# A change to a kernel

A Trainium2 kernel in Tile for eight cores. Each change is traced through the code before it is run; then its result is given, and at the end why.

## The inputs

From the reference program:

~~~python
D_MODEL = 1024
BATCH = 1
SEQ = 1024
DEPTH = 2
CHUNK = 64
N_A = max(1, DEPTH // 2)
N_B = DEPTH - N_A
GDN_HEADS = 8
GDN_HEAD_DIM = 128
GDN_WIDTH = GDN_HEADS * GDN_HEAD_DIM
CONV_WIDTH = 4
SB_HEADS = 16
SB_HEAD_DIM = 64
SB_WIDTH = SB_HEADS * SB_HEAD_DIM
Q_BLOCK = 128
EPS = 1e-6
kernel_name = "yoco_gdn_stickbreaking_trunk"
_drawn_inputs = setup_float32
def setup_float32(seed: int = 0) -> dict:
    key = jax.random.key(0)
    ks = jax.random.split(key, 24)
    D = D_MODEL
    nrm = lambda k, shape, s: jax.random.normal(k, shape, jnp.float32) * s
    dt = jnp.exp(jax.random.uniform(ks[8], (N_A, GDN_HEADS), minval=np.log(1e-3), maxval=np.log(1e-1)))
    return {
        "x": nrm(ks[0], (BATCH, SEQ, D), 1.0),
        "c": nrm(ks[1], (BATCH, D), 1.0),
        "norm_g": 1.0 + nrm(ks[2], (DEPTH, D), 0.02),
        "w_ada": nrm(ks[3], (DEPTH, D, 3 * D), 0.5 * D ** -0.5),
        "b_ada": nrm(ks[4], (DEPTH, 3 * D), 0.02),
        "w_in_a": nrm(ks[5], (N_A, D, 4 * GDN_WIDTH + 2 * GDN_HEADS), D ** -0.5),
        "conv_w_a": nrm(ks[6], (N_A, CONV_WIDTH, 3 * GDN_WIDTH), CONV_WIDTH ** -0.5),
        "a_log_a": jnp.log(jax.random.uniform(ks[7], (N_A, GDN_HEADS), minval=1.0, maxval=16.0)),
        "dt_bias_a": dt + jnp.log(-jnp.expm1(-dt)),
        "o_gain_a": 1.0 + nrm(ks[9], (N_A, GDN_HEAD_DIM), 0.02),
        "w_out_a": nrm(ks[10], (N_A, GDN_WIDTH, D), GDN_WIDTH ** -0.5),
        "kv_norm_g": 1.0 + nrm(ks[11], (D,), 0.02),
        "w_ada_kv": nrm(ks[12], (D, 2 * D), 0.5 * D ** -0.5),
        "b_ada_kv": nrm(ks[13], (2 * D,), 0.02),
        "w_kv": nrm(ks[14], (D, 2 * SB_WIDTH), D ** -0.5),
        "k_gain": 1.0 + nrm(ks[15], (SB_HEAD_DIM,), 0.02),
        "w_in_b": nrm(ks[16], (N_B, D, 2 * SB_WIDTH), D ** -0.5),
        "q_gain_b": 1.0 + nrm(ks[17], (N_B, SB_HEAD_DIM), 0.02),
        "w_out_b": nrm(ks[18], (N_B, SB_WIDTH, D), SB_WIDTH ** -0.5),
    }
def setup_float32(seed=0):
    import zlib
    import numpy as np
    out = dict(_drawn_inputs(seed))
    spreads = {}
    factors = {'norm_g': 7.725,
     'b_ada': 2.929,
     'o_gain_a': 8.0,
     'kv_norm_g': 8.0,
     'b_ada_kv': 8.0,
     'k_gain': 8.0,
     'q_gain_b': 8.0}
    for name, (base, spread) in spreads.items():
        noise = np.random.default_rng([zlib.crc32(name.encode()), seed]).standard_normal(out[name].shape)
        drawn = base * np.exp(spread * noise) if base else spread * noise
        out[name] = __import__('jax').numpy.asarray(drawn.astype(out[name].dtype))
    for name, factor in factors.items():
        out[name] = (out[name] * factor).astype(out[name].dtype)
    return out
def setup_inputs():
    return {k: jnp.asarray(v).astype(jnp.bfloat16) for k, v in setup_float32(0).items()}
~~~

## The kernel

This version passes the check below. Parts that the changes do not touch are left out, as marked.

~~~python
from concourse import mybir
import concourse.bass as bass
from concourse.libnrt import get_dma_mask_from_physical
from concourse.replica_groups import PhysicalAddress, logical_to_physical_core_id
ACT = mybir.ActivationFunctionType
OP = mybir.AluOpType
AX = mybir.AxisListType
ET_ = mybir.EngineType
BF = mybir.dt.bfloat16
HF = mybir.dt.float16
F32 = mybir.dt.float32
G8 = [list(range(8))]
AXES = ("core_a", "core_b", "hbm")
def input_shard_spec():
    return {
        "w_ada": (None, None, AXES),
        "w_ada_kv": (None, AXES),
        "a_log_a": (None, AXES),
        "dt_bias_a": (None, AXES),
    }
def kernel(tc, ins, outs):
    nc = tc.nc
    with tc.manual_schedule(engines={ET_.PE, ET_.SP}):
        body(tc, nc, ins, outs)
def phys_of(arm, rank):
    chip = arm.logical - arm.logical % 8
    return logical_to_physical_core_id(chip + rank, arm.node_id_4, trn_type="TRN2")
def to_root(arm, rank):
    return PhysicalAddress.from_phys(phys_of(arm, rank), node_id=arm.node_id_4)
def engines_of(arm, rank):
    return get_dma_mask_from_physical(int(arm) % 128, phys_of(arm, rank))
def arrivals(arm):
    here = phys_of(arm, 0)
    return sum(bin(get_dma_mask_from_physical(phys_of(arm, r), here)).count("1") for r in range(8))
def run_interleaved(main, fill, n=1):
    for _ in main:
        for _ in range(n):
            next(fill, None)
    for _ in fill:
        pass
def body(tc, nc, ins, outs):
    V, S, P, T, Y = nc.vector, nc.scalar, nc.gpsimd, nc.tensor, nc.sync
    out = outs[0]
    pools = {}
    def open_pool(name, **kw):
        cm = tc.sbuf_pool(name=name, **kw)
        pools[name] = cm
        return cm.__enter__()
    def close_pool(name):
        pools.pop(name).__exit__(None, None, None)
    sb = open_pool("sb", bufs=1)
    wk = open_pool("wk", bufs=2)
    pp_cm = tc.psum_pool(name="ps", bufs=8)
    pp = pp_cm.__enter__()
    pa = open_pool("pa", bufs=1)
    def bank(dt=F32, n=None):
        return pp.tile([128, n or (512 if dt == F32 else 1024)], dt, name="b", tag="b")
    def t_(shape, dt, name, tag=None, pool=None, at=None):
        if at is None:
            return (pool or sb).tile(shape, dt, name=name, tag=tag or name)
        return pa.tile(shape, dt, name=name, tag=tag or name, offset=at)
    def flat(ap):
        return ap.rearrange("p a b -> p (a b)")
    def after(ins_, dep, reason):
        tc.add_manual_dep(ins_.ins, dep.ins.name, mybir.DependencyInfo(mybir.DependencyClass.Sync, mybir.DependencyReason.DATA), reason=reason)
    O_X = 0
    O_H = O_X + 16384
    O_W = O_H + 16384
    O_A0 = O_W + 8256
    O_PRE = O_A0 + 6144
    O_ACT = O_PRE + 6336
    O_DG = O_ACT + 6144
    O_ET = O_DG + 3072
    O_M1 = O_ET + 4096
    O_STG = O_M1 + 10240
    O_G0 = O_STG + 6144
    O_TH = O_G0 + 2048
    x = ins["x"]
    def rows(ap):
        return ap.rearrange("(a b) -> a b", b=128)
    start = tc.manual_schedule(engines={ET_.PE, ET_.SP, ET_.Pool, ET_.DVE, ET_.Activation})
    start.__enter__()
    RC = t_([8, 128], BF, "RC", at=O_PRE + 4096)
    Y.dma_start(out=RC[:], in_=rows(ins["c"][0, :]))
    wada_src = ins["w_ada"].rearrange("l (k p) c -> p k l c", p=128)
    wada0 = t_([128, 8, 384], BF, "wada0", at=O_A0)
    Y.dma_start(out=wada0[:], in_=wada_src[:, :, 0, :])
    R0 = t_([32, 128], BF, "R0", at=O_PRE + 4352)
    Y.dma_start(out=R0[0:24, :], in_=rows(ins["b_ada"][0, :]))
    Y.dma_start(out=R0[24:32, :], in_=rows(ins["norm_g"][0, :]))
    pid = Y.partition_id()
    xown = t_([128, 1024], BF, "xown")
    Y.dma_start(out=xown[:], in_=x[0, bass.ds(pid * 128, 128), :])
    xt = [t_([128, 1024], BF, f"x{i}", at=O_X + 2048 * i) for i in range(8)]
    def load_x(i):
        return Y.dma_start(out=xt[i][:], in_=x[0, 128 * i : 128 * i + 128, :])
    for i in range(4):
        load_x(i)
    zer = t_([128, 512], BF, "zer", at=O_PRE + 2048 * 3)
    V.memset(zer[:], 0.0)
    def warm(n, w=512, src=None):
        wb = bank()
        z = zer if src is None else src
        for _ in range(n):
            T.matmul(wb[:, 0:w], lhsT=z[:, 0:128], rhs=z[:, 0:w], start=True, stop=True)
    mod0 = t_([128, 8, 4], F32, "mod0")
    cc0 = tc.collective(replica_groups=G8, shared_outs=[mod0[:]], sems=1)
    cc = cc0.__enter__()
    warm(6)
    idn = t_([128, 128], BF, "idn")
    P.memset(idn[:], 0.0)
    P.affine_select(out=idn[:], in_=idn[:], pattern=[[-1, 128]], compare_op=OP.not_equal, fill=1.0, base=0, channel_multiplier=1)
    idh = t_([128, 128], HF, "idh")
    V.tensor_copy(idh[:], idn[:])
    mhalf = t_([128, 16], F32, "mhalf")
    P.memset(mhalf[:], -0.5)
    ones = t_([128, 128], BF, "ones")
    P.memset(ones[:], 1.0)
    U = t_([128, 128], BF, "U")
    P.affine_select(out=U[:], in_=ones[:], pattern=[[1, 128]], compare_op=OP.is_ge, fill=0.0, base=0, channel_multiplier=-1)
    NU = t_([128, 128], BF, "NU")
    P.tensor_scalar(NU[:], U[:], -1.0, None, OP.mult)
    SU = t_([128, 128], HF, "SU")
    P.affine_select(out=SU[:], in_=ones[:], pattern=[[1, 128]], compare_op=OP.is_ge, fill=0.0, base=-1, channel_multiplier=-1)
    z1 = wk.tile([128, 128], BF, name="dgt", tag="dgt", bufs=4)
# ... lines 126 to 131 left out
    def make_mask(b_):
        m = wk.tile([128, 64], HF, name="mw", tag="mw")
        n2 = 64 // b_
        P.memset(m[:], 1.0)
        mv = m[:].rearrange("p (g j) -> p g j", j=b_)
        P.affine_select(out=mv, in_=mv, pattern=[[-2 * b_, n2], [0, b_]], compare_op=OP.is_ge, fill=0.0, base=-b_, channel_multiplier=1)
        P.affine_select(out=mv, in_=mv, pattern=[[2 * b_, n2], [0, b_]], compare_op=OP.is_ge, fill=0.0, base=2 * b_ - 1, channel_multiplier=-1)
        m4 = t_([128, 256], HF, f"mm{b_}")
        P.tensor_copy(m4[:].rearrange("p (a b) -> p a b", a=4), m[:].unsqueeze(1).to_broadcast([128, 4, 64]))
        masks[b_] = m4
    rc = bank(BF)
    T.transpose(rc[:, 0:8], RC[:], idn[0:8, 0:8])
    thc = t_([128, 8], F32, "thc")
    S.activation(thc[:], rc[:, 0:8], ACT.Tanh, scale=0.5)
    ca = t_([128, 8], HF, "ca")
    V.scalar_tensor_tensor(ca[:], thc[:], 1.0, rc[:, 0:8], OP.add, OP.mult)
    warm(8)
    mp = bank()
    for j in range(3):
        for k in range(8):
            T.matmul(mp[:, j : j + 1], lhsT=wada0[:, k, 128 * j : 128 * j + 128], rhs=ca[:, k : k + 1], start=(k == 0), stop=(k == 7))
    LV = (1, 2, 4, 8, 16, 32, 64)
    ev = t_([128, 7], F32, "ev")
    for l, b_ in enumerate(LV):
        V.reduce_sum(ev[:, l : l + 1], idn[:].rearrange("p (g h j) -> p g h j", h=2, j=b_)[:, :, 0, :], AX.XY)
    Ys = [t_([128, 4, 128], HF, f"Y{h}") for h in range(2)]
    for h in range(2):
        V.memset(Ys[h][:], 0.0)
    dt32 = t_([128, 2], F32, "dt32")
    xs = [t_([128, 1024], HF, f"xs{i}", at=O_STG + 2048 * i if i < 3 else O_M1 + 2048 * (i - 3)) for i in range(8)]
    def rsqrt_(o, i_, scale):
        n = i_.shape[1]
        P.tensor_scalar(o, i_, scale, 1e-6, OP.mult, OP.add)
        P.tensor_tensor(o, o, mhalf[:, 0:n], OP.pow)
    mod0s = t_([128, 4], F32, "mod0s")
    ssx = t_([128, 3], F32, "ssx")
    jx = [t_([128, 512], BF, f"jx{i}", at=O_PRE + 1024 * i) for i in range(2)]
    S.activation(jx[0][:], xown[:, 0:512], ACT.Square, accum_out=ssx[:, 0:1])
    V.scalar_tensor_tensor(jx[1][:], xown[:, 512:1024], 1.0, xown[:, 512:1024], OP.mult, OP.mult, accum_out=ssx[:, 1:2])
    rs_op = P.tensor_tensor(ssx[:, 2:3], ssx[:, 0:1], ssx[:, 1:2], OP.add)
    rsqrt_(mod0s[:, 3:4], ssx[:, 2:3], 1.0 / 1024)
    V.tensor_scalar(mod0s[:, 0:3], mp[:, 0:3], 0.5, None, OP.mult)
    (r,) = cc.sems
    cc.remote_dma_broadcast_einops(mod0[:], mod0s[:], remote_sem=r, repeat="R p f -> S p R f")
    cc.wait_inc(r, 16, acquire=[mod0[:]])
    cc0.__exit__(None, None, None)
    trig0 = cc.last_trigger
    def behind(d, dep=None):
        after(d, trig0 if dep is None else dep, "behind a send")
    for i in range(4, 8):
        behind(load_x(i), rs_op)
    wz = t_([128, 8, 130], BF, "wz", at=O_W)
    wq3 = [t_([128, 8, 128], BF, f"wq{q}", at=O_W + 2112 + 2048 * q) for q in range(3)]
    wina = ins["w_in_a"][0, :, :].rearrange("(k p) c -> p k c", p=128)
    RCW = t_([12, 128], BF, "RCW")
    cw = ins["conv_w_a"][0, :, :]
    for qi in (1, 0, 2):
        behind(Y.dma_start(out=RCW[4 * qi : 4 * qi + 4, :], in_=cw[:, bass.ds(pid * 128 + 1024 * qi, 128)]))
    dtf = t_([128, 2], BF, "sc2")
    behind(Y.dma_start(out=dtf[:, 0:1], in_=ins["a_log_a"][0:1, 0:1].to_broadcast([128, 1])))
    behind(Y.dma_start(out=dtf[:, 1:2], in_=ins["dt_bias_a"][0:1, 0:1].to_broadcast([128, 1])))
    for j in range(2):
        behind(Y.dma_start(out=wz[:, :, 128 + j : 129 + j], in_=wina[:, :, bass.ds(pid + 4096 + 8 * j, 1)]))
    behind(Y.dma_start(out=wz[:, :, 0:128], in_=wina[:, :, bass.ds(pid * 128 + 3072, 128)]))
    for q in (1, 0, 2):
        behind(Y.dma_start(out=wq3[q][:], in_=wina[:, :, bass.ds(pid * 128 + 1024 * q, 128)]))
    rp0 = bank(BF)
    T.transpose(rp0[:, 0:32], R0[:], idn[0:32, 0:32])
    RT0 = t_([128, 32], F32, "RT0")
    V.tensor_copy(RT0[:], rp0[:, 0:32])
    warm(4)
    rsx = mod0[:, :, 3]
    m0 = t_([128, 24], F32, "m0")
    sc0 = t_([128, 8], F32, "sc0")
    def scale_x(i, eng):
        if eng is S:
            S.activation(xs[i][:], xt[i][:], ACT.Copy, scale=mod0[:, i, 3:4])
            return
        eng.tensor_scalar(xs[i][:], xt[i][:], mod0[:, i, 3:4], None, OP.mult)
    for b_ in LV:
        make_mask(b_)
    scale_x(0, V)
    scale_x(1, S)
    scale_x(2, V)
    V.tensor_tensor(m0[:].rearrange("p (r j) -> p r j", j=3), mod0[:, :, 0:3], RT0[:, 0:24].rearrange("p (r j) -> p r j", j=3), OP.add)
    V.scalar_tensor_tensor(sc0[:], m0[:, 8:16], 1.0, RT0[:, 24:32], OP.add, OP.mult)
    scale_x(4, V)
    scale_x(3, S)
    hT = [[t_([128, 512], HF, f"hT{k}_{hh}", at=O_H + 8192 * hh + 1024 * k) for k in range(8)] for hh in range(2)]
    def trans_x(hh):
        bs = [bank(HF) for _ in range(4)]
        for i in range(4):
            for k in range(8):
                c0 = 512 * (k % 2) + 128 * i
                T.transpose(bs[k // 2][:, c0 : c0 + 128], xs[4 * hh + i][:, 128 * k : 128 * k + 128], idh[:])
            if hh == 0:
                warm(1)
        return bs
    def evac_x(hh, b, g, eng):
        for k in (2 * g, 2 * g + 1):
            src = b[:, 512 * (k % 2) : 512 * (k % 2) + 512]
            if eng is S:
                S.activation(hT[hh][k][:], src, ACT.Identity, scale=sc0[:, k : k + 1], bias=m0[:, k : k + 1])
            else:
                V.tensor_scalar(hT[hh][k][:], src, sc0[:, k : k + 1], m0[:, k : k + 1], OP.mult, OP.add)
    bx0 = trans_x(0)
    evac_x(0, bx0[0], 0, S)
# ... lines 239 to 247 left out
    RTC = t_([128, 12], F32, "RTC")
# ... lines 249 to 254 left out
    evac_x(1, bx1[1], 1, V)
    evac_x(1, bx1[2], 2, V)
    R = t_([64, 128], BF, "R")
    P.memset(R[:], 0.0)
    behind(Y.dma_start(out=R[0:24, :], in_=rows(ins["b_ada"][1, :])))
    behind(Y.dma_start(out=R[24:40, :], in_=rows(ins["b_ada_kv"])))
    behind(Y.dma_start(out=R[40:48, :], in_=rows(ins["norm_g"][1, :])))
    behind(Y.dma_start(out=R[48:56, :], in_=rows(ins["kv_norm_g"])))
    for j in range(2):
        behind(Y.dma_start(out=R[56:57, 64 * j : 64 * j + 64], in_=ins["k_gain"].rearrange("(o a) -> o a", o=1)))
        behind(Y.dma_start(out=R[57:58, 64 * j : 64 * j + 64], in_=ins["q_gain_b"][0:1, :]))
    behind(Y.dma_start(out=R[58:59, :], in_=ins["o_gain_a"][0:1, :]))
    wada1 = t_([128, 8, 384], BF, "wada1", at=O_M1)
    behind(Y.dma_start(out=wada1[:], in_=wada_src[:, :, 1, :]))
    wadk = t_([128, 8, 256], BF, "wadk", at=O_M1 + 6144)
    behind(Y.dma_start(out=wadk[:], in_=ins["w_ada_kv"].rearrange("(k p) c -> p k c", p=128)))
    dcv = [t_([128, 4, 128], HF, f"dcv{q}", at=O_DG + 1024 * q) for q in range(3)]
    def taps(q):
        for j in range(4):
            P.tensor_scalar(dcv[q][:, j, :], idn[:], RTC[:, 4 * q + j : 4 * q + j + 1], None, OP.mult)
    taps(1)
    gates = [t_([128, 1024], HF, "gate0", at=O_G0), t_([128, 1024], HF, "gate1", at=O_ET)]
    def gate_gen(gi, mm, eng):
        for hh in range(2):
            b = bank()
            for i in range(4):
                k = 4 * hh + i
                dgt = wk.tile([128, 128], HF, name="dgt", tag="dgt", bufs=4)
                eng.tensor_scalar(dgt[:], idn[:], mm[:, 16 + k : 17 + k], None, OP.mult)
                T.matmul(b[:, 128 * i : 128 * i + 128], lhsT=ones[:], rhs=dgt[:], start=True, stop=True)
            S.copy(gates[gi][:, 512 * hh : 512 * hh + 512], b[:])
            yield
    Xs, XTs = [], []
    for h in range(2):
        for nm, l in (("X", Xs), ("XT", XTs)):
            t = t_([128, 4, 128], HF, f"{nm}s{h}", at=O_X + 12288 + 2048 * (nm == "X") + 1024 * h)
            V.tensor_copy(t[:], idh[:].unsqueeze(1).to_broadcast([128, 4, 128]))
            l.append(t)
    pre = [[t_([128, 515], HF, f"pre{qi}_{hh}", at=O_PRE + 1056 * (3 * hh + qi)) for qi in range(3)] for hh in range(2)]
    act = [[t_([128, 512], HF, f"act{qi}_{hh}", at=O_ACT + 1024 * (3 * hh + qi)) for qi in range(3)] for hh in range(2)]
    for q in range(3):
        V.memset(pre[0][q][:, 0:3], 0.0)
    zs = t_([128, 8, 128], HF, "zs", at=O_A0 + 4096)
    zab = t_([128, 8, 2], F32, "zab")
    zbanks = {}
    def th_tile(n=512):
        return wk.tile([128, n], F32, name="th", tag="th")
    def zab_proj(hh):
        for i2 in range(2):
            b = bank()
            for i in range(2):
                c0 = 128 * (2 * i2 + i)
                for k in range(8):
                    T.matmul(b[:, 130 * i : 130 * i + 130], lhsT=hT[hh][k][:, c0 : c0 + 128], rhs=wz[:, k, :], start=(k == 0), stop=(k == 7))
            b3 = b[:, 0:260].rearrange("p (a c) -> p a c", c=130)
            t0 = 4 * hh + 2 * i2
            V.tensor_copy(zab[:, t0 : t0 + 2, :], b3[:, :, 128:130])
            zbanks[t0] = b3
    def zsilu(t0):
        b3 = zbanks.pop(t0)[:, :, 0:128]
        th = th_tile(256)
        t3 = th[:].rearrange("p (a c) -> p a c", a=2)
        S.activation(t3, b3, ACT.Tanh, scale=0.5)
        V.scalar_tensor_tensor(zs[:, t0 : t0 + 2, :], t3, 1.0, b3, OP.add, OP.mult)
    def proj(hh, qi, eng):
        b = bank()
        for k in range(8):
            T.matmul(b[:], lhsT=wq3[qi][:, k, :], rhs=hT[hh][k][:], start=(k == 0), stop=(k == 7))
            if k % 2 == 1:
                yield
        (S.copy if eng is S else V.tensor_copy)(pre[hh][qi][:, 3:515], b[:])
        if hh == 0:
            P.tensor_copy(pre[1][qi][:, 0:3], pre[0][qi][:, 512:515])
    def conv(hh, qi):
        b = bank()
        for j in range(4):
            T.matmul(b[:], lhsT=dcv[qi][:, j, :], rhs=pre[hh][qi][:, j : j + 512], start=(j == 0), stop=(j == 3))
            if j % 2 == 1:
                yield
        th = th_tile()
        S.activation(th[:], b[:], ACT.Tanh, scale=0.5)
        yield
        V.scalar_tensor_tensor(act[hh][qi][:], th[:], 1.0, b[:], OP.add, OP.mult)
    def run(g):
        for _ in g:
            pass
# ... lines 341 to 347 left out
    zab_proj(1)
    S.activation(ya[:], zab[:, :, 1], ACT.Softplus, bias=dt32[:, 1:2])
    ghi = t_([128, 8], BF, "ghi")
    V.tensor_scalar(ghi[:], ya[:], ea[:, 0:1], None, OP.mult)
    glo = t_([128, 8], BF, "glo")
    V.scalar_tensor_tensor(glo[:], ya[:], ea[:, 0:1], ghi[:], OP.mult, OP.subtract)
    S.activation(beta[:], zab[:, :, 0], ACT.Tanh, scale=0.5)
    P.tensor_scalar(beta[:], beta[:], 0.5, 0.5, OP.mult, OP.add)
    k1 = proj(1, 1, V)
    run(k1)
    k0c = conv(0, 1)
    run(k0c)
    b = bank()
    T.matmul(b[:, 0:8], lhsT=U[:], rhs=ghi[:], start=True, stop=False)
    T.matmul(b[:, 0:8], lhsT=U[:], rhs=glo[:], start=False, stop=True)
    T.matmul(b[:, 8:16], lhsT=ones[:], rhs=ghi[:], start=True, stop=False)
    T.matmul(b[:, 8:16], lhsT=ones[:], rhs=glo[:], start=False, stop=True)
    eg2 = t_([128, 16], F32, "eg2")
    S.activation(eg2[:], b[:, 0:16], ACT.Exp, scale=-1.0)
    eg, egl = eg2[:, 0:8], eg2[:, 8:16]
    gc = t_([128, 8], F32, "gc")
# ... lines 369 to 372 left out
    ET = [t_([128, 4, 128], HF, f"ET{h}", at=O_ET + 1024 * h) for h in range(2)]
    ETs = [t_([128, 4, 128], HF, f"ETs{h}", at=O_ET + 2048 + 1024 * h) for h in range(2)]
    def decay(h):
        b = bank()
        for i in range(4):
            n = 4 * h + i
            o = b[:, 128 * i : 128 * i + 128]
            hi, lo = ghi[:, n : n + 1].to_broadcast([128, 128]), glo[:, n : n + 1].to_broadcast([128, 128])
            T.matmul(o, lhsT=hi, rhs=U[:], start=True, stop=False)
            T.matmul(o, lhsT=lo, rhs=U[:], start=False, stop=False)
            T.matmul(o, lhsT=NU[:], rhs=hi, start=False, stop=False)
            T.matmul(o, lhsT=NU[:], rhs=lo, start=False, stop=False)
            T.matmul(o, lhsT=idn[:], rhs=mpos[:], start=False, stop=True)
        S.activation(flat(ET[h][:]), b[:], ACT.Exp, scale=-1.0)
        V.tensor_tensor(ETs[h][:], ET[h][:], SU[:].unsqueeze(1).to_broadcast([128, 4, 128]), OP.mult)
    decay(0)
    next(gg, None)
# ... lines 390 to 402 left out
    HT = {}
# ... lines 404 to 406 left out
    for j, nm in enumerate(("u", "wn", "MT", "QT", "og")):
        HT[nm] = [t_([128, 4, 128], HF, f"{nm}{h}", at=O_H + 2048 * j + 1024 * h) for h in range(2)]
    Sb = [t_([128, 128], HF, f"Sb{n}", at=O_A0 + 2048 + 256 * n) for n in range(8)]
    ogT = t_([128, 8, 128], HF, "ogT", at=O_PRE)
# ... lines 411 to 413 left out
    RT = t_([128, 64], F32, "RT")
    def bc(ap, n=4):
        return ap.unsqueeze(2).to_broadcast([128, n, 128])
    def v4(b):
        return b[:, 0:512].rearrange("p (a b) -> p a b", a=4)
    def sumsq(h, qi, eng):
        a_ = act[h][qi]
        sq = wk.tile([128, 512], HF, name="sq", tag="sq")
        eng.tensor_tensor(sq[:], a_[:], a_[:], OP.mult)
        b = bank(n=8)
        for i in range(4):
            T.matmul(b[:, i : i + 1], lhsT=sq[:, 128 * i : 128 * i + 128], rhs=ones[:, 0:1], start=True, stop=True)
        o = 8 * (qi == 0) + 4 * h
        V.tensor_scalar(ss[:, o : o + 4], b[:, 0:4], 4e-6, None, OP.add)
# ... lines 428 to 444 left out
    def trans4(a_):
        b = bank(HF, n=512)
        for i in range(4):
            T.transpose(b[:, 128 * i : 128 * i + 128], a_[:, 128 * i : 128 * i + 128], idh[:])
        return v4(b)
    def scale4(dst, src, sc, h):
        for i in range(4):
            S.activation(dst[:, i, :], src[:, i, :], ACT.Copy, scale=sc[:, 4 * h + i : 4 * h + i + 1])
    def prep_k(h):
        c4 = slice(4 * h, 4 * h + 4)
        bk = trans4(act[h][1])
        yield
        scale4(HT["ke"][h], bk, eg, h)
        V.tensor_tensor(HT["kdec"][h][:], bk, bc(kd[:, c4]), OP.mult)
        for i in range(4):
            P.tensor_scalar(HT["dM"][h][:, i, :], idh[:], egl[:, 4 * h + i : 4 * h + i + 1], None, OP.mult)
        yield
    def prep_v(h):
        c4 = slice(4 * h, 4 * h + 4)
        bv = trans4(act[h][2])
        yield
        V.tensor_tensor(HT["vb"][h][:], bv, bc(ik[:, c4]), OP.mult)
# ... lines 467 to 481 left out
    def cols(t, lb, par):
        return t.rearrange("p a (g h j) -> p (a g) h j", h=2, j=lb)[:, :, par, :]
    def cols1(t, lb, par):
        return t.rearrange("p (g h j) -> p g h j", h=2, j=lb)[:, :, par, :]
    def solve_level(h, l):
        lb = LV[l]
        NT, X, XT = HT["NT"][h], Xs[h], XTs[h]
# ... lines 489 to 508 left out
    def post(h):
        c4 = slice(4 * h, 4 * h + 4)
        XT = XTs[h]
# ... lines 512 to 536 left out
    def out_block(n):
        h, i = n // 4, n % 4
        attT, u, QT = (HT[nm][h] for nm in ("attT", "u", "QT"))
        ob = bank(n=128)
        T.matmul(ob[:], lhsT=attT[:, i, :], rhs=u[:, i, :], start=True, stop=(n == 0))
        if n > 0:
            T.matmul(ob[:], lhsT=QT[:, i, :], rhs=Sb[n][:], start=False, stop=True)
        j = wk.tile([128, 128], BF, name="jo", tag="jo")
        S.activation(j[:], ob[:], ACT.Square, scale=(4.0 / 128) ** 0.5, accum_out=so[:, n : n + 1])
        obs[n] = ob
    def out_scale(n):
        c2 = slice(n - 1, n + 1)
        P.tensor_tensor(fr[:, c2], so[:, c2], e2[:, c2], OP.add)
        P.tensor_tensor(fr[:, c2], fr[:, c2], mhalf[:, 0:2], OP.pow)
    def out_gate(n):
        for m in (n - 1, n):
            V.scalar_tensor_tensor(HT["og"][m // 4][:, m % 4, :], obs.pop(m)[:], fr[:, m : m + 1], zs[:, m, :], OP.mult, OP.mult)
    def out_trans(n):
        tb = bank(HF, n=256)
        for j, m in enumerate((n - 1, n)):
            T.transpose(tb[:, 128 * j : 128 * j + 128], HT["og"][m // 4][:, m % 4, :], idh[:])
        S.activation(flat(ogT[:, n - 1 : n + 1, :]), tb[:], ACT.Copy, scale=RT[:, 58:59])
# ... lines 559 to 579 left out
    def params_T():
        rp1 = bank(BF)
        T.transpose(rp1[:, 0:64], R[:], idn[0:64, 0:64])
        V.tensor_copy(RT[:], rp1[:, 0:64])
        yield
    mp1 = []
    def mod1_gen():
# ... lines 587 to 595 left out
        mod1 = t_([128, 8, 8], F32, "mod1")
        with tc.collective(replica_groups=G8, shared_outs=[mod1[:]], sems=1) as cc:
            (r,) = cc.sems
            cc.remote_dma_broadcast_einops(mod1[:], mod1s[:], remote_sem=r, repeat="R p f -> S p R f")
            cc.wait_inc(r, 16, acquire=[mod1[:]])
        mp1.extend([mod1])
        yield
    def mod1_use():
        mod1 = mp1[0]
        m1 = t_([128, 24], F32, "m1")
        P.tensor_tensor(m1[:].rearrange("p (r j) -> p r j", j=3), mod1[:, :, 0:3], RT[:, 0:24].rearrange("p (r j) -> p r j", j=3), OP.add)
        mk = t_([128, 16], F32, "mk")
        P.tensor_tensor(mk[:].rearrange("p (r j) -> p r j", j=2), mod1[:, :, 3:5], RT[:, 24:40].rearrange("p (r j) -> p r j", j=2), OP.add)
        sc1 = t_([128, 8], F32, "sc1")
        P.tensor_scalar(sc1[:], m1[:, 8:16], 1.0, None, OP.add)
        P.tensor_tensor(sc1[:], sc1[:], RT[:, 40:48], OP.mult)
        sck = t_([128, 8], F32, "sck")
        P.tensor_scalar(sck[:], mk[:, 8:16], 1.0, None, OP.add)
        P.tensor_tensor(sck[:], sck[:], RT[:, 48:56], OP.mult)
        kqg = t_([128, 1], F32, "kqg")
        P.tensor_scalar(kqg[:], RT[:, 56:57], 0.125, None, OP.mult)
        P.tensor_tensor(kqg[:], kqg[:], RT[:, 57:58], OP.mult)
        return m1, mk, sc1, sck, kqg
    woap = t_([128, 8, 1024], HF, "woap")
    wkv = t_([128, 8, 2048], BF, "wkv")
    winb = t_([128, 8, 2048], BF, "winb")
    def bulk_loads():
        big = [(wkv, ins["w_kv"][:, :], j) for j in (0, 1)] + [(winb, ins["w_in_b"][0, :, :], j) for j in (0, 1)]
        big += [(wkv, ins["w_kv"][:, :], j) for j in (2, 3)] + [(winb, ins["w_in_b"][0, :, :], j) for j in (2, 3)]
        for k in range(8):
            wst = t_([128, 1024], BF, f"woa{k}", at=O_STG + 2048 * (k % 3))
            behind(Y.dma_start(out=wst[:], in_=ins["w_out_a"][0, 128 * k : 128 * k + 128, :]))
            (V if k % 3 == 2 else P).tensor_tensor(woap[:, k, :], wst[:], gates[0][:], OP.mult)
            if k >= 2:
                load_big(*big.pop(0))
            yield
        for w in big:
            load_big(*w)
    def load_big(w, src, j):
        for k in range(0, 8, 2):
            behind(Y.dma_start(out=w[:, k : k + 2, 512 * j : 512 * j + 512], in_=src.rearrange("(k p) c -> p k c", p=128)[:, k : k + 2, 512 * j : 512 * j + 512]))
    decay(1)
    gram(0)
    gram(1)
    def solver(h):
        for l in range(7):
            yield from solve_level(h, l)
    def fill_v():
        yield from proj(0, 2, S)
        yield from proj(1, 2, S)
        yield from conv(0, 2)
        yield from conv(1, 2)
        yield from prep_v(0)
        yield from prep_v(1)
        yield from params_T()
        yield from mod1_gen()
    def fill_q():
        yield from prep_k(0)
        yield from proj(0, 0, S)
        yield from prep_k(1)
        yield from proj(1, 0, S)
        yield from conv(0, 0)
        yield from conv(1, 0)
        yield from prep_q(0)
        yield from prep_q(1)
    def z_gen():
        zsilu(4)
        yield
        zsilu(6)
        yield
    def both(*gens):
        gens = list(gens)
        while gens:
            for g_ in list(gens):
                try:
                    next(g_)
                except StopIteration:
                    gens.remove(g_)
                    continue
                yield
# ... lines 676 to 683 left out
                next(f, None)
        if st_ % 2 == 0:
            next(bl, None)
    run(sv[0])
    run(sv[1])
    run(f)
    run(bl)
    run(post(0))
    run(post(1))
    run(scan())
    ogA = t_([128, 8, 128], HF, "ogA", at=O_PRE + 2048)
    def a2a(dst, src):
        with tc.collective(replica_groups=G8, shared_outs=[dst[:]], sems=1) as cc:
            (r,) = cc.sems
            cc.remote_dma_broadcast_einops(dst[:], src[:], remote_sem=r, rearrange="R p S f -> S p R f")
            cc.wait_inc(r, 16, acquire=[dst[:]])
        return cc.last_trigger
    trig1 = a2a(ogA, ogT)
    m1, mk, sc1, sck, kqg = mod1_use()
    run(gate_gen(1, m1, V))
    wobp = t_([128, 8, 1024], HF, "wobp")
    wobs = []
    for k in range(8):
        wst = t_([128, 1024], BF, f"wob{k}", at=O_H + 2048 * k)
        behind(Y.dma_start(out=wst[:], in_=ins["w_out_b"][0, 128 * k : 128 * k + 128, :]), trig1)
        wobs.append(wst)
    warm(4, src=xown)
    x1 = t_([128, 1024], F32, "x1")
    ss1 = t_([128, 2], F32, "ss1")
    yb = []
    for hh in range(2):
        sl = slice(512 * hh, 512 * hh + 512)
        b = bank()
        T.matmul(b[:], lhsT=idn[:], rhs=xown[:, sl], start=True, stop=False)
        for k in range(8):
            T.matmul(b[:], lhsT=ogA[:, k, :], rhs=woap[:, k, sl], start=False, stop=(k == 7))
        j = wk.tile([128, 512], BF, name="j5", tag="th")
        S.activation(j[:], b[:], ACT.Square, accum_out=ss1[:, hh : hh + 1])
        yb.append(b)
    rs1 = t_([128, 1], F32, "rs1")
    V.tensor_add(rs1[:], ss1[:, 0:1], ss1[:, 1:2])
    rsqrt_(rs1[:], rs1[:], 1.0 / 1024)
    xn = t_([128, 1024], HF, "xn", at=O_PRE + 4096)
    V.tensor_scalar(xn[:, 0:512], yb[0][:], rs1[:, 0:1], None, OP.mult)
    S.activation(xn[:, 512:1024], yb[1][:], ACT.Copy, scale=rs1[:, 0:1])
    V.tensor_copy(x1[:, 0:512], yb[0][:])
    S.copy(x1[:, 512:1024], yb[1][:])
    bA, bB = bank(HF), bank(HF)
    for b in (bA, bB):
        for k in range(8):
            T.transpose(b[:, 128 * k : 128 * k + 128], xn[:, 128 * k : 128 * k + 128], idh[:])
    hk = [t_([128, 128], HF, f"hk{k}") for k in range(8)]
    hq = [t_([128, 128], HF, f"hq{k}") for k in range(8)]
    for k in range(8):
        V.tensor_scalar(hk[k][:], bA[:, 128 * k : 128 * k + 128], sck[:, k : k + 1], mk[:, k : k + 1], OP.mult, OP.add)
        S.activation(hq[k][:], bB[:, 128 * k : 128 * k + 128], ACT.Identity, scale=sc1[:, k : k + 1], bias=m1[:, k : k + 1])
    start.__exit__(None, None, None)
    for k in range(8):
        V.tensor_tensor(wobp[:, k, :], wobs[k][:], gates[1][:], OP.mult)
    close_pool("pa")
    pb = open_pool("pb", bufs=1, reuse_waits="tile")
    st = {n: t_([128, 8, 128], HF, n, pool=pb) for n in ("kTs", "qTs", "vs", "zTs", "kTa", "qTa", "va", "zTa", "o2", "oA")}
    kTs, qTs, vs, zTs, kTa, qTa, va, zTa, o2, oA = st.values()
    def proj1(h, w, c0):
        b = bank()
        for k in range(8):
            T.matmul(b[:], lhsT=h[k][:], rhs=w[:, k, c0 : c0 + 512], start=(k == 0), stop=(k == 7))
        return b
    def head_norm(b):
        b3 = b[:].rearrange("p (a d) -> p a d", d=64)
        s2 = pb.tile([128, 8, 64], F32, name="s2", tag="s2", bufs=2)
        S.activation(s2[:], b3, ACT.Square)
        ssh = wk.tile([128, 8], F32, name="ssh", tag="ssh")
        V.reduce_sum(ssh[:], s2[:], AX.X)
        rsh = wk.tile([128, 8], F32, name="rsh", tag="rsh")
        rsqrt_(rsh[:], ssh[:], 1.0 / 64)
        nb = pb.tile([128, 512], HF, name="nb", tag="nb", bufs=4)
        V.tensor_tensor(nb[:].rearrange("p (a d) -> p a d", d=64), b3, rsh[:].unsqueeze(2).to_broadcast([128, 8, 64]), OP.mult)
        return nb
    def to_T(nb, dst, hh, scale):
        tb = bank(HF, n=512)
        for i in range(4):
            T.transpose(tb[:, 128 * i : 128 * i + 128], nb[:, 128 * i : 128 * i + 128], idh[:])
        o = flat(dst[:, 4 * hh : 4 * hh + 4, :])
        if scale is None:
            S.copy(o, tb[:])
        else:
            S.activation(o, tb[:], ACT.Copy, scale=scale)
    nk0 = head_norm(proj1(hk, wkv, 0))
    nk1 = head_norm(proj1(hk, wkv, 512))
    nq0 = head_norm(proj1(hq, winb, 0))
    nq1 = head_norm(proj1(hq, winb, 512))
    to_T(nk0, kTs, 0, kqg[:, 0:1])
    to_T(nk1, kTs, 1, kqg[:, 0:1])
    a2a(kTa, kTs)
    bv0 = proj1(hk, wkv, 1024)
    to_T(nq0, qTs, 0, None)
    bv1 = proj1(hk, wkv, 1536)
    to_T(nq1, qTs, 1, None)
    a2a(qTa, qTs)
    S.copy(flat(vs[:, 0:4, :]), bv0[:])
    V.tensor_copy(flat(vs[:, 4:8, :]), bv1[:])
    a2a(va, vs)
    zz = []
    for hh in range(2):
        b = proj1(hq, winb, 1024 + 512 * hh)
        sg = pb.tile([128, 512], F32, name="sg", tag="sg", bufs=2)
        S.activation(sg[:], b[:], ACT.Sigmoid)
        z_ = pb.tile([128, 512], HF, name="zz", tag="zz", bufs=2)
        V.tensor_tensor(z_[:], b[:], sg[:], OP.mult)
        zz.append(z_)
    for hh in range(2):
        to_T(zz[hh], zTs, hh, None)
    a2a(zTa, zTs)
    kflat = flat(kTa[:])
    def att_logits(i, h):
        n = 128 * (i + 1)
        hp = slice(64 * h, 64 * h + 64)
        keep = pb.tile([128, 1024], F32, name="keep", tag="keep", bufs=3)
        for c0 in range(0, n, 512):
            cw_ = min(512, n - c0)
            b = bank()
            T.matmul(b[:, 0:cw_], lhsT=qTa[hp, i, :], rhs=kflat[hp, c0 : c0 + cw_], start=True, stop=(c0 + cw_ < n))
            if c0 + cw_ == n:
                T.matmul(b[:, cw_ - 128 : cw_], lhsT=idn[:], rhs=mkeep[:], start=False, stop=True)
            S.activation(keep[:, c0 : c0 + cw_], b[:, 0:cw_], ACT.Sigmoid, scale=-1.0)
        A = pb.tile([128, 1040], F32, name="A", tag="A", bufs=3)
        P.memset(A[:, n : n + 1], 1.0)
        kr = keep[:, 0:n][:, ::-1]
        V.tensor_tensor_scan(A[:, 0:n][:, ::-1], kr, kr, 1.0, OP.mult, OP.bypass)
        w = pb.tile([128, 1024], HF, name="w", tag="w", bufs=3)
        P.tensor_tensor(w[:, 0:n], A[:, 1 : n + 1], A[:, 0:n], OP.subtract)
        return w
    def att_trans(i, h, w):
        n = 128 * (i + 1)
        tb = bank(HF)
        for s in range(i + 1):
            T.transpose(tb[:, 128 * s : 128 * s + 128], w[:, 128 * s : 128 * s + 128], idh[:])
        wT = pb.tile([128, 1024], HF, name="wT", tag="wT", bufs=3)
        S.copy(wT[:, 0:n], tb[:, 0:n])
        return wT
    oTs = {}
    def att_out(i, h, wT):
        hp = slice(64 * h, 64 * h + 64)
        if h == 0:
            oTs[i] = bank(n=128)
        oT = oTs[i]
        for s in range(i + 1):
            T.matmul(oT[hp, :], lhsT=va[:, s, hp], rhs=wT[:, 128 * s : 128 * s + 128], start=(s == 0), stop=(s == i))
        if h == 1:
            V.tensor_tensor(o2[:, i, :], oT[:], zTa[:, i, :], OP.mult)
    units = [(i, h) for i in range(7, -1, -1) for h in range(2)]
    ws, wts = {}, {}
    for step in range(len(units) + 4):
        if step < len(units):
            ws[step] = att_logits(*units[step])
        if 0 <= step - 2 < len(units):
            wts[step - 2] = att_trans(*units[step - 2], ws.pop(step - 2))
        if 0 <= step - 3 < len(units):
            att_out(*units[step - 3], wts.pop(step - 3))
    a2a(oA, o2)
    xo = t_([128, 1024], BF, "xo", pool=pb)
    xall = t_([128, 8, 1024], BF, "xall", tag="wkv")
    for hh in range(2):
        sl = slice(512 * hh, 512 * hh + 512)
        b = bank()
        for k in range(8):
            T.matmul(b[:], lhsT=oA[:, k, :], rhs=wobp[:, k, sl], start=(k == 0), stop=(k == 7))
        V.tensor_tensor(xo[:, sl], b[:], x1[:, sl], OP.add)
    with tc.collective(replica_groups=G8, shared_outs=[xall[:]], sems=2) as cc:
        for arm in tc.SwitchCoreId([ET_.Pool], n=512):
            me = arm.logical % 8
            root = to_root(arm, 0)
            for hh in range(2):
                sl = slice(512 * hh, 512 * hh + 512)
                cc.remote_dma(xall[:, me, sl], xo[:, sl], remote_sem=cc.sems[hh], pid=root.pnc, routing_id=root.rid, dma_engine_mask=engines_of(arm, 0))
            if me == 0:
                for hh in range(2):
                    cc.wait_inc(cc.sems[hh], arrivals(arm), acquire=[xall[:, :, 512 * hh : 512 * hh + 512]])
    with tc.If(pid == 0):
        for hh in range(2):
            sl = slice(512 * hh, 512 * hh + 512)
            for i in range(0, 8, 2):
                rows2 = out[0, 128 * i : 128 * i + 256, sl].rearrange("(a p) c -> p a c", p=128)
                Y.dma_start(out=rows2, in_=xall[:, i : i + 2, sl])
    close_pool("pb")
    pp_cm.__exit__(None, None, None)
    close_pool("wk")
    close_pool("sb")
~~~

## The check

Each version is built for the chip and then run in the instruction-level simulator with its race detector on. The run must end, and the outputs must be finite and agree with the reference within bounds. A version can fail by a data race, a semaphore race, a deadlock, NaN or inf, wrong values, a read of memory that it has not written, or a refusal by the build. The simulator fills memory that was never written with NaN and refuses most reads of bytes that still belong to an earlier tile. Tile gives a tile its slot at its first write; tiles of one tag take their slots in the order in which the code first writes them, while other ready work may be reordered; a deadlock over slots is found when the kernel is built. The race detector takes semaphore waits and drains, with what follows from them, as order. Queue order serves between TensorE's matmuls and transposes, except in the row-tile case below; on another engine it does not order a compute instruction's write after an earlier compute instruction's read, whatever the distance. It also counts as data races, when nothing orders them, two engines on one PSUM bank and 32-partition quadrant, reads included; two matmuls from different row tiles of one tiling mode into one bank and quadrant; and two Pool instructions in which different Q7 cores both read or both write the same 16 partitions, the cores being counted from each operand's start partition. A wait on an engine's compute instruction covers its earlier compute instructions. Most reads of SBUF or PSUM bytes last written under another tensor's name are refused, padding included.

## Change 1, to the kernel above

~~~diff
--- before.py
+++ after.py
@@ -20,7 +20,7 @@
     }
 def kernel(tc, ins, outs):
     nc = tc.nc
-    with tc.manual_schedule(engines={ET_.PE, ET_.SP}):
+    with tc.manual_schedule(engines={ET_.PE, ET_.SP, ET_.Pool, ET_.DVE, ET_.Activation}):
         body(tc, nc, ins, outs)
 def phys_of(arm, rank):
     chip = arm.logical - arm.logical % 8
@@ -78,8 +78,6 @@
     x = ins["x"]
     def rows(ap):
         return ap.rearrange("(a b) -> a b", b=128)
-    start = tc.manual_schedule(engines={ET_.PE, ET_.SP, ET_.Pool, ET_.DVE, ET_.Activation})
-    start.__enter__()
     RC = t_([8, 128], BF, "RC", at=O_PRE + 4096)
     Y.dma_start(out=RC[:], in_=rows(ins["c"][0, :]))
     wada_src = ins["w_ada"].rearrange("l (k p) c -> p k l c", p=128)
@@ -707,8 +705,20 @@
         wst = t_([128, 1024], BF, f"wob{k}", at=O_H + 2048 * k)
         behind(Y.dma_start(out=wst[:], in_=ins["w_out_b"][0, 128 * k : 128 * k + 128, :]), trig1)
         wobs.append(wst)
-    warm(4, src=xown)
+    eps = t_([128, 1], F32, "eps")
+    V.memset(eps[:], 1e-6)
+    hb2 = t_([128, 2], BF, "hb2")
+    V.memset(hb2[:], 0.0)
+    V.memset(hb2[0:64, 0:1], 1.0)
+    V.memset(hb2[64:128, 1:2], 1.0)
+    tiny = t_([128, 1], F32, "tiny")
+    S.activation(tiny[:], eps[:], ACT.Sqrt)
+    warm(10, src=xown)
+    def rsqrt_act(o, i_, scale):
+        S.activation(o, i_, ACT.Sqrt, scale=scale, bias=eps[:, 0:1])
+        V.reciprocal(o, o)
     x1 = t_([128, 1024], F32, "x1")
+    x1h = t_([128, 1024], HF, "xn", at=O_PRE + 4096)
     ss1 = t_([128, 2], F32, "ss1")
     yb = []
     for hh in range(2):
@@ -719,83 +729,109 @@
             T.matmul(b[:], lhsT=ogA[:, k, :], rhs=woap[:, k, sl], start=False, stop=(k == 7))
         j = wk.tile([128, 512], BF, name="j5", tag="th")
         S.activation(j[:], b[:], ACT.Square, accum_out=ss1[:, hh : hh + 1])
+        V.tensor_copy(x1h[:, sl], b[:])
+        if hh == 0:
+            S.copy(x1[:, sl], b[:])
         yb.append(b)
     rs1 = t_([128, 1], F32, "rs1")
     V.tensor_add(rs1[:], ss1[:, 0:1], ss1[:, 1:2])
-    rsqrt_(rs1[:], rs1[:], 1.0 / 1024)
-    xn = t_([128, 1024], HF, "xn", at=O_PRE + 4096)
-    V.tensor_scalar(xn[:, 0:512], yb[0][:], rs1[:, 0:1], None, OP.mult)
-    S.activation(xn[:, 512:1024], yb[1][:], ACT.Copy, scale=rs1[:, 0:1])
-    V.tensor_copy(x1[:, 0:512], yb[0][:])
-    S.copy(x1[:, 512:1024], yb[1][:])
-    bA, bB = bank(HF), bank(HF)
-    for b in (bA, bB):
-        for k in range(8):
-            T.transpose(b[:, 128 * k : 128 * k + 128], xn[:, 128 * k : 128 * k + 128], idh[:])
+    rsqrt_act(rs1[:], rs1[:], 1.0 / 1024)
+    dg1 = t_([128, 128], HF, "dg1")
+    V.tensor_scalar(dg1[:], idh[:], rs1[:, 0:1], None, OP.mult)
+    warm(4, src=xown)
+    xb = [bank(), bank()]
+    for k in range(8):
+        T.matmul(xb[k // 4][:, 128 * (k % 4) : 128 * (k % 4) + 128], lhsT=x1h[:, 128 * k : 128 * k + 128], rhs=dg1[:], start=True, stop=True)
     hk = [t_([128, 128], HF, f"hk{k}") for k in range(8)]
     hq = [t_([128, 128], HF, f"hq{k}") for k in range(8)]
-    for k in range(8):
-        V.tensor_scalar(hk[k][:], bA[:, 128 * k : 128 * k + 128], sck[:, k : k + 1], mk[:, k : k + 1], OP.mult, OP.add)
-        S.activation(hq[k][:], bB[:, 128 * k : 128 * k + 128], ACT.Identity, scale=sc1[:, k : k + 1], bias=m1[:, k : k + 1])
-    start.__exit__(None, None, None)
-    for k in range(8):
-        V.tensor_tensor(wobp[:, k, :], wobs[k][:], gates[1][:], OP.mult)
+    def modulate(o, k, sc, sh, eng):
+        src = xb[k // 4][:, 128 * (k % 4) : 128 * (k % 4) + 128]
+        if eng is S:
+            S.activation(o[:], src, ACT.Identity, scale=sc[:, k : k + 1], bias=sh[:, k : k + 1])
+        else:
+            V.tensor_scalar(o[:], src, sc[:, k : k + 1], sh[:, k : k + 1], OP.mult, OP.add)
+    for k in (0, 4, 1, 5, 2, 6, 3, 7):
+        modulate(hk[k], k, sck, mk, V if k < 4 else S)
+    for k in (0, 4, 1, 5, 2, 6, 3, 7):
+        modulate(hq[k], k, sc1, m1, V if k < 4 else S)
+    V.tensor_copy(x1[:, 512:1024], yb[1][:])
     close_pool("pa")
     pb = open_pool("pb", bufs=1, reuse_waits="tile")
-    st = {n: t_([128, 8, 128], HF, n, pool=pb) for n in ("kTs", "qTs", "vs", "zTs", "kTa", "qTa", "va", "zTa", "o2", "oA")}
-    kTs, qTs, vs, zTs, kTa, qTa, va, zTa, o2, oA = st.values()
-    def proj1(h, w, c0):
+    kTs, kTa, vs, va, zTs, zTa, o2, oA = (t_([128, 8, 128], HF, n, pool=pb) for n in ("kTs", "kTa", "vs", "va", "zTs", "zTa", "o2", "oA"))
+    qTs, qTa = (t_([128, 8, 130], HF, n, pool=pb) for n in ("qTs", "qTa"))
+    nk = [t_([128, 512], HF, f"nk{h}", pool=pb) for h in range(2)]
+    rqn = t_([128, 8, 2], F32, "rqn", pool=pb)
+    ccq = tc.collective(replica_groups=G8, shared_outs=[kTa[:], qTa[:], va[:], zTa[:]], sems=4)
+    cc = ccq.__enter__()
+    def send(j, dst, src):
+        cc.remote_dma_broadcast_einops(dst[:], src[:], remote_sem=cc.sems[j], rearrange="R p S f -> S p R f")
+        cc.wait_inc(cc.sems[j], 16, acquire=[dst[:]])
+    def proj_t(h, w, c0):
         b = bank()
         for k in range(8):
             T.matmul(b[:], lhsT=h[k][:], rhs=w[:, k, c0 : c0 + 512], start=(k == 0), stop=(k == 7))
         return b
-    def head_norm(b):
+    def proj_f(h, w, c0):
+        b = bank()
+        for i in range(4):
+            for k in range(8):
+                T.matmul(b[:, 128 * i : 128 * i + 128], lhsT=w[:, k, c0 + 128 * i : c0 + 128 * i + 128], rhs=h[k][:], start=(k == 0), stop=(k == 7))
+        return b
+    def norm_k(b, hh):
         b3 = b[:].rearrange("p (a d) -> p a d", d=64)
         s2 = pb.tile([128, 8, 64], F32, name="s2", tag="s2", bufs=2)
         S.activation(s2[:], b3, ACT.Square)
-        ssh = wk.tile([128, 8], F32, name="ssh", tag="ssh")
-        V.reduce_sum(ssh[:], s2[:], AX.X)
         rsh = wk.tile([128, 8], F32, name="rsh", tag="rsh")
-        rsqrt_(rsh[:], ssh[:], 1.0 / 64)
-        nb = pb.tile([128, 512], HF, name="nb", tag="nb", bufs=4)
-        V.tensor_tensor(nb[:].rearrange("p (a d) -> p a d", d=64), b3, rsh[:].unsqueeze(2).to_broadcast([128, 8, 64]), OP.mult)
-        return nb
-    def to_T(nb, dst, hh, scale):
+        V.reduce_sum(rsh[:], s2[:], AX.X)
+        rsqrt_act(rsh[:], rsh[:], 1.0 / 64)
+        V.tensor_tensor(nk[hh][:].rearrange("p (a d) -> p a d", d=64), b3, rsh[:].unsqueeze(2).to_broadcast([128, 8, 64]), OP.mult)
+    def trans_k(hh):
         tb = bank(HF, n=512)
         for i in range(4):
-            T.transpose(tb[:, 128 * i : 128 * i + 128], nb[:, 128 * i : 128 * i + 128], idh[:])
-        o = flat(dst[:, 4 * hh : 4 * hh + 4, :])
-        if scale is None:
-            S.copy(o, tb[:])
-        else:
-            S.activation(o, tb[:], ACT.Copy, scale=scale)
-    nk0 = head_norm(proj1(hk, wkv, 0))
-    nk1 = head_norm(proj1(hk, wkv, 512))
-    nq0 = head_norm(proj1(hq, winb, 0))
-    nq1 = head_norm(proj1(hq, winb, 512))
-    to_T(nk0, kTs, 0, kqg[:, 0:1])
-    to_T(nk1, kTs, 1, kqg[:, 0:1])
-    a2a(kTa, kTs)
-    bv0 = proj1(hk, wkv, 1024)
-    to_T(nq0, qTs, 0, None)
-    bv1 = proj1(hk, wkv, 1536)
-    to_T(nq1, qTs, 1, None)
-    a2a(qTa, qTs)
+            T.transpose(tb[:, 128 * i : 128 * i + 128], nk[hh][:, 128 * i : 128 * i + 128], idh[:])
+        S.activation(flat(kTs[:, 4 * hh : 4 * hh + 4, :]), tb[:], ACT.Copy, scale=kqg[:, 0:1])
+    sqs = [pb.tile([128, 512], BF, name="sqq", tag="sqq", bufs=2) for _ in range(2)]
+    rqb = bank(n=16)
+    def square_q(b, hh):
+        S.activation(sqs[hh][:], b[:], ACT.Square)
+        V.tensor_copy(qTs[:, 4 * hh : 4 * hh + 4, 0:128], b[:].rearrange("p (a t) -> p a t", t=128))
+    def sum_q(hh):
+        for i in range(4):
+            j = 4 * hh + i
+            T.matmul(rqb[:, 2 * j : 2 * j + 2], lhsT=sqs[hh][:, 128 * i : 128 * i + 128], rhs=hb2[:], start=True, stop=True)
+    bk0 = proj_t(hk, wkv, 0)
+    norm_k(bk0, 0)
+    bk1 = proj_t(hk, wkv, 512)
+    norm_k(bk1, 1)
+    bq0 = proj_f(hq, winb, 0)
+    square_q(bq0, 0)
+    trans_k(0)
+    bq1 = proj_f(hq, winb, 512)
+    trans_k(1)
+    send(0, kTa, kTs)
+    square_q(bq1, 1)
+    sum_q(0)
+    bv0 = proj_t(hk, wkv, 1024)
+    sum_q(1)
+    rq = wk.tile([128, 16], F32, name="rq", tag="rq")
+    S.activation(rq[:], rqb[:], ACT.Sqrt, scale=1.0 / 64, bias=eps[:, 0:1])
+    S.activation(tiny[:], eps[:], ACT.Sigmoid)
+    V.reciprocal(rq[:], rq[:])
+    V.tensor_copy(qTs[:, :, 128:130], rq[:].rearrange("p (a h) -> p a h", h=2))
+    send(1, qTa, qTs)
     S.copy(flat(vs[:, 0:4, :]), bv0[:])
-    V.tensor_copy(flat(vs[:, 4:8, :]), bv1[:])
-    a2a(va, vs)
-    zz = []
-    for hh in range(2):
-        b = proj1(hq, winb, 1024 + 512 * hh)
+    bv1 = proj_t(hk, wkv, 1536)
+    S.copy(flat(vs[:, 4:8, :]), bv1[:])
+    send(2, va, vs)
+    def proj_z(hh):
+        b = proj_f(hq, winb, 1024 + 512 * hh)
         sg = pb.tile([128, 512], F32, name="sg", tag="sg", bufs=2)
         S.activation(sg[:], b[:], ACT.Sigmoid)
-        z_ = pb.tile([128, 512], HF, name="zz", tag="zz", bufs=2)
-        V.tensor_tensor(z_[:], b[:], sg[:], OP.mult)
-        zz.append(z_)
-    for hh in range(2):
-        to_T(zz[hh], zTs, hh, None)
-    a2a(zTa, zTs)
+        V.tensor_tensor(flat(zTs[:, 4 * hh : 4 * hh + 4, :]), b[:], sg[:], OP.mult)
+    for k in range(8):
+        V.tensor_tensor(wobp[:, k, :], wobs[k][:], gates[1][:], OP.mult)
     kflat = flat(kTa[:])
+    V.tensor_scalar(rqn[:], qTa[:, :, 128:130], -1.0, None, OP.mult)
     def att_logits(i, h):
         n = 128 * (i + 1)
         hp = slice(64 * h, 64 * h + 64)
@@ -803,10 +839,11 @@
         for c0 in range(0, n, 512):
             cw_ = min(512, n - c0)
             b = bank()
-            T.matmul(b[:, 0:cw_], lhsT=qTa[hp, i, :], rhs=kflat[hp, c0 : c0 + cw_], start=True, stop=(c0 + cw_ < n))
-            if c0 + cw_ == n:
+            last = c0 + cw_ == n
+            T.matmul(b[:, 0:cw_], lhsT=qTa[hp, i, 0:128], rhs=kflat[hp, c0 : c0 + cw_], start=True, stop=not last)
+            if last:
                 T.matmul(b[:, cw_ - 128 : cw_], lhsT=idn[:], rhs=mkeep[:], start=False, stop=True)
-            S.activation(keep[:, c0 : c0 + cw_], b[:, 0:cw_], ACT.Sigmoid, scale=-1.0)
+            S.activation(keep[:, c0 : c0 + cw_], b[:, 0:cw_], ACT.Sigmoid, scale=rqn[:, i, h : h + 1])
         A = pb.tile([128, 1040], F32, name="A", tag="A", bufs=3)
         P.memset(A[:, n : n + 1], 1.0)
         kr = keep[:, 0:n][:, ::-1]
@@ -832,9 +869,14 @@
             T.matmul(oT[hp, :], lhsT=va[:, s, hp], rhs=wT[:, 128 * s : 128 * s + 128], start=(s == 0), stop=(s == i))
         if h == 1:
             V.tensor_tensor(o2[:, i, :], oT[:], zTa[:, i, :], OP.mult)
-    units = [(i, h) for i in range(7, -1, -1) for h in range(2)]
+    units = [(i, h) for i in (0, 7, 6, 5, 4, 3, 2, 1) for h in range(2)]
     ws, wts = {}, {}
     for step in range(len(units) + 4):
+        if step == 2:
+            proj_z(0)
+            proj_z(1)
+            send(3, zTa, zTs)
+            ccq.__exit__(None, None, None)
         if step < len(units):
             ws[step] = att_logits(*units[step])
         if 0 <= step - 2 < len(units):
~~~

### Trace

1. Hunks in order.
 - `kernel`: the outer `manual_schedule` now names all five engines. The inner `start` block goes, so Pool, DVE and Activation keep written order to the end.
 - After the `wob` loads: new sb tiles `eps`, `hb2`, `tiny`; `warm(10)`; `rsqrt_act`; `x1h` (tag `xn`, at O_PRE + 4096).
 - x1 section: `x1h` is copied raw, a diagonal `dg1` does the scaling inside a matmul, and banks `xb` feed `modulate`. `start.__exit__` and the `wobp` loop are removed here.
 - pb section: eight [128, 8, 128] tiles, `qTs`/`qTa` of 130 columns, `nk`, `rqn`, and one collective `ccq` with four semaphores. The `wobp` loop reappears after `proj_z` is defined.
 - Attention: `rqn` becomes the sigmoid scale, the unit order starts at i = 0, and z is projected at step 2.

2. New operands. `S.activation(o, i_, ACT.Sqrt, scale=scale, bias=eps[:, 0:1])` takes a [128, 1] fp32 bias that `V.memset(eps[:], 1e-6)` wrote. `hb2` is zeroed whole, then filled on partitions 0-63 of column 0 and 64-127 of column 1. Each matmul pairs HF with HF or BF with BF. `tiny` is written by ACT only. All are written under their own names first, so these are legal.

3. Is the x1 arithmetic kept? For k = 0, 4 and 7 the matmul gives x1h[:, 128k:].T @ diag(rs1), written to `xb[0]` columns 0, `xb[1]` columns 0 and `xb[1]` columns 384. That is the transposed, scaled block, 512 fp32 columns a bank. `modulate` reads k < 4 on DVE and k >= 4 on ACT, so the two engines use different banks. Each column is written once with start=True. On `yb`, ACT Square and the DVE copy share a bank, but the Trainium skill's PSUM page warns of reads against reads, and the language layer serialises same-bank pairs of two engines. This part closes.

4. Do the q norms line up? `rqb[:, 2j:2j+2]` is sqs block i transposed times `hb2`: tokens on partitions, two heads of pair j = 4hh+i. At j = 0 that is columns 0-1, at j = 7 columns 14-15. `rq` goes into `qTs[:, j, 128:130]`, travels to core j with its block, and lands in `qTa[:, R, 128:130]`. `rqn[:, i, h:h+1]` is then -1/rms for each query token, as the partition scalar of the logits. `kqg` holds both gains on the key side. The mask is now scaled as well; mkeep's value is in left-out lines, but 1/rms is positive. No fault follows from the printed lines.

5. PSUM slots. First writes run bk0, bk1, bq0, tb, bq1, tb, rqb, bv0, bv1. `rqb` takes its slot at `sum_q(0)`, not at `bank(n=16)`. bk0 and bk1 are read by norm_k, bq0 by square_q, and bv0 before bv1 is written. At most a few of eight banks are live, and no first write waits for a read written after it.

6. Semaphores. `send(j)` uses `cc.sems[j]`, each waited once for 16 with its own `acquire`. The four streams do not share a count. `send(3)` follows both `proj_z` calls, `zTa` is first read by att_out at step 4, and step 2 issues its send earlier. `va` is first read at step 3, after `send(2)`. Order on the semaphores holds.

7. The moved loop: `V.tensor_tensor(wobp[:, k, :], wobs[k][:], gates[1][:], OP.mult)`. Who owns `wobs` when it is read? `wst = t_([128, 1024], BF, f"wob{k}", at=O_H + 2048 * k)` puts them in `pa`, bytes 16384 to 32768. `gates[1]` is in `pa` too, at O_ET = 62720. Before, the loop stood above `close_pool("pa")`; now it stands below both `close_pool("pa")` and `open_pool("pb", ..., reuse_waits="tile")`. The tiles are thus read after their pool has been handed over.

8. Does pb really cover those bytes before the read? The sb tiles alone include `wkv` and `winb` (32 KiB each) and `woap` and `wobp` (16 KiB each), 96 KiB, and `pa` runs to 85248 bytes. pb holds keep 12288, A 12480, w and wT 6144 each, the stage tiles 16384 + 4160, s2 and sg 4096 each, and more: about 70 KiB. With roughly 208 KiB usable, as the skill's SBUF page gives, pb has to reuse pa's span. Taking its tags in call order from the base:
 - kTs, kTa, vs, va, zTs, zTa, o2, oA: 8 × 2048, bytes 0-16384, the dead O_X region;
 - qTs: 16384-18464, over wob0 and the first bytes of wob1;
 - qTa: 18464-20544, over wob1 and wob2;
 - nk0, nk1: 20544-22592, over wob2 and wob3;
 - rqn, sqq, s2: on to about 28800, over wob3 to wob6.
 Another placement order would move these numbers, but the 16 KiB of `wobs` lie inside a span that pb fills mostly with tiles.

9. Which of these are written before the loop? `norm_k(bk0, 0)` writes s2 on ACT and then `nk[0]` on DVE. `square_q(bq0, 0)` writes sqq on ACT, then `V.tensor_copy(qTs[:, 4 * hh ...])` on DVE. All stand above the `wobp` loop. Manual scheduling now holds DVE to written order, so the loop cannot be lifted in front of them as ready work.

10. Following the wait: with `reuse_waits="tile"`, the first write of nk0 or qTs waits for release of the wob tile under it, and a tile's release depends on all its accessors. One accessor of wob0, wob1 or wob2 is the `wobp` multiply, later on the same DVE queue. DVE stands at the nk0 write waiting for wob2's release; wob2's release waits for trip k = 2 of the loop; that trip is behind the nk0 write. s2 adds a second form: ACT waits for the loop, while DVE's `V.reduce_sum(rsh[:], s2[:], AX.X)`, before the loop, waits for ACT. Neither cycle can unwind.

11. Could it instead run through? If closing pa counted as the release, regardless of later reads, nk0 and qTs would overwrite wob bytes and the loop would read bytes last written under another name, a refused read. A rule against using a tile of a closed pool would refuse the build. None of these variants gives correct `wobp`. Only a layout keeping every early pb tile off `wobs` and `gates[1]` would let it pass.

12. Remaining places. `x1h` at O_PRE + 4096 is read by the xb matmuls before the close. `ccq` has `qTa` among its outputs, so its readiness would also wait on the same wob bytes. In `a2a(oA, o2)`, `o2` and `oA` lie over dead O_X bytes.

13. Weighing: sections 2 to 6 hold. The moved `wobp` loop reads pa tiles after pb tiles over them have been first-written in fixed order. By the release rule this is a slot cycle, met when the kernel is built; a stale read is the second possibility, a refusal the third. The forecast is a deadlock.

Verdict before the run: it deadlocks (chance of passing: 24 in 100).

### Result

The version deadlocked.

~~~text
concourse.bass_interp.DeadlockException: Deadlock detected!
Core 0, ins I-1719, BassTilePoolBoundary (release boundary of pool pa) from kernel.py::50 deadlocked waiting for instruction I-1895, InstTensorTensor from kernel.py::832 to complete in instruction I-1719
Core 0, ins I-1719, BassTilePoolBoundary (release boundary of pool pa) from kernel.py::50 deadlocked waiting for instruction I-1897, InstTensorTensor from kernel.py::832 to complete in instruction I-1719
Core 0, ins I-1719, BassTilePoolBoundary (release boundary of pool p
~~~

## Trying a fix

Steps 7 and 10 found it. I-1719, the release boundary of pool `pa` (line 50), waits for I-1895 and I-1897, `InstTensorTensor` at line 832: by type and place, the moved `wobp` loop. The message is cut. Those multiplies must precede `close_pool("pa")`.

~~~diff
--- before.py
+++ after.py
@@ -756,4 +756,6 @@
         modulate(hq[k], k, sc1, m1, V if k < 4 else S)
     V.tensor_copy(x1[:, 512:1024], yb[1][:])
+    for k in range(8):
+        V.tensor_tensor(wobp[:, k, :], wobs[k][:], gates[1][:], OP.mult)
     close_pool("pa")
     pb = open_pool("pb", bufs=1, reuse_waits="tile")
@@ -829,6 +831,4 @@
         S.activation(sg[:], b[:], ACT.Sigmoid)
         V.tensor_tensor(flat(zTs[:, 4 * hh : 4 * hh + 4, :]), b[:], sg[:], OP.mult)
-    for k in range(8):
-        V.tensor_tensor(wobp[:, k, :], wobs[k][:], gates[1][:], OP.mult)
     kflat = flat(kTa[:])
     V.tensor_scalar(rqn[:], qTa[:, :, 128:130], -1.0, None, OP.mult)
~~~

The last printed readers of `wobs` and `gates[1]` now precede the boundary, and they wait only for the `w_out_b` loads, behind `trig1`, and for the gate copies. No byte or bank is added. The remaining risk is hidden by the deadlock: `ccq` stays open while steps 0 and 1 read `kTa` and `qTa` inside it, and Pool keeps written order with the sends among that work. No printed line makes these a cycle, so a pass is likelier. Chance of passing: 77 in 100.

The patched version passed the check.

The run confirms that moving the loop above `close_pool("pa")` cures the deadlock and that open `ccq` makes no cycle; the patched version was not run on a chip. It gives up the late place: on DVE the multiplies now stand before the work of `norm_k`. The cause's "must precede `close_pool("pa")`" is too strong: `wobs` and `gates[1]` in sb, if they fitted there, would lift that need. No other printed place shows the slip.

## Why change 1 failed

The release boundary of a pool also waits for accesses to its tiles that are written after the close, as the message shows. Before the change the loop stood above `close_pool("pa")`, after `start.__exit__`, so no pb write stood ahead of it. Which pb write closes the ring is not printed.

The build stops while the instructions are being ordered, so no program exists and nothing reaches a chip.

The trace in hindsight. Steps 7, 9 and 10 decided it. The recounted numbers stand: O_ET is 62720, `wobs` spans 16384 to 32768, pb is about 70 KiB.

One sentence of step 2 is false by the printed code: "Each matmul pairs HF with HF or BF with BF". `proj_t` and `proj_f` pair the HF tiles `hk` and `hq` with the BF tiles `wkv` and `winb`. The slip has no effect on the result, since `proj1` in the kernel above pairs them in the same way and passes. Step 10's "the first write of nk0 or qTs waits for release of the wob tile under it" is a guess at the pair: the message prints a release boundary for all of pool pa. Step 8's addresses are likewise an assumed layout.

The result settles step 11: neither the stale read nor the refusal was met first. Steps 3, 4 and 6 are borne out by the patched version in the simulator; step 4's mask value lay in left-out lines.

To carry over. When a loop is moved past a pool's close and its engine is put under manual order, list every tile of the closed pool that it still reads, and check whether earlier instructions on that engine write tiles of the pool opened over that space, or wait for another engine's instruction that does.
